# A change to a kernel

A Trainium2 kernel in raw Bass. Each change is traced through the code before it is run; then its result is given, and at the end why.

## The inputs

From the reference program:

~~~python
D_MODEL = 1024
BATCH = 1
SEQ = 256
DEPTH = 2
MEM_LEN = 256
N_EVEN = (DEPTH + 1) // 2
N_ODD = DEPTH // 2
EPS = 1e-6
NEG_BIG = -1e30
TINY = 1e-30
HGRN_HEADS = 4
HGRN_DK = 128
HGRN_DV = 128
HGRN_WIDTH = HGRN_HEADS * HGRN_DK
HGRN_CHUNK = 64
CONV_CH = D_MODEL - HGRN_WIDTH
CONV_WIDTH = 31
EVEN_IN = 4 * HGRN_WIDTH + 2 * CONV_CH
DA_HEADS = 8
DA_HEAD_DIM = 64
DA_VDIM = 2 * DA_HEAD_DIM
ODD_IN = 3 * DA_HEADS * 2 * DA_HEAD_DIM
Q_BLOCK = 128
REL_BUCKETS = 32
REL_MAX_DIST = 128
XA_HEADS = 4
XA_HEAD_DIM = D_MODEL // XA_HEADS
N_GROUPS = 4
EXPERTS_PER_GROUP = 4
N_EXPERTS = N_GROUPS * EXPERTS_PER_GROUP
TOP_K = 2
EXPERT_FF = 512
kernel_name = "hybrid_hgrn2_conv_diffattn_hmoe"
_drawn_inputs = setup_inputs
def setup_inputs(seed: int = 0) -> dict:
    key = jax.random.key(seed)
    ks = iter(jax.random.split(key, 40))
    nrm = lambda shape, scale: jax.random.normal(next(ks), shape, jnp.float32) * scale
    gain = lambda shape: 1.0 + nrm(shape, 0.05)
    D = D_MODEL
    return {
        "x": nrm((BATCH, SEQ, D), 1.0),
        "mem": nrm((BATCH, MEM_LEN, D), 1.0),
        "rel_bias": nrm((REL_BUCKETS, DA_HEADS), 0.5),
        "mem_norm_g": gain((D,)),
        "final_norm_g": gain((D,)),
        "hgrn_lb": nrm((N_EVEN, HGRN_WIDTH), 0.5),
        "norm_mix_g": gain((DEPTH, D)),
        "norm_xattn_g": gain((DEPTH, D)),
        "norm_ffn_g": gain((DEPTH, D)),
        "even_w_in": nrm((N_EVEN, D, EVEN_IN), D ** -0.5),
        "even_w_out": nrm((N_EVEN, HGRN_HEADS * HGRN_DV + CONV_CH, D), (HGRN_HEADS * HGRN_DV + CONV_CH) ** -0.5),
        "hgrn_norm_g": gain((N_EVEN, HGRN_DV)),
        "conv_dw": nrm((N_EVEN, CONV_WIDTH, CONV_CH), CONV_WIDTH ** -0.5),
        "conv_db": nrm((N_EVEN, CONV_CH), 0.02),
        "conv_ln_g": gain((N_EVEN, CONV_CH)),
        "conv_ln_b": nrm((N_EVEN, CONV_CH), 0.02),
        "odd_w_qkv": nrm((N_ODD, D, ODD_IN), D ** -0.5),
        "odd_w_out": nrm((N_ODD, DA_HEADS * DA_VDIM, D), (DA_HEADS * DA_VDIM) ** -0.5),
        "lam_q1": nrm((N_ODD, DA_HEAD_DIM), 0.1),
        "lam_k1": nrm((N_ODD, DA_HEAD_DIM), 0.1),
        "lam_q2": nrm((N_ODD, DA_HEAD_DIM), 0.1),
        "lam_k2": nrm((N_ODD, DA_HEAD_DIM), 0.1),
        "subln_g": gain((N_ODD, DA_VDIM)),
        "xa_wq": nrm((DEPTH, D, D), D ** -0.5),
        "xa_wkv": nrm((DEPTH, D, 2 * D), D ** -0.5),
        "xa_wo": nrm((DEPTH, D, D), D ** -0.5),
        "moe_w_grp": nrm((DEPTH, D, N_GROUPS), D ** -0.5),
        "moe_b_grp": nrm((DEPTH, N_GROUPS), 0.01),
        "moe_w_exp": nrm((DEPTH, D, N_EXPERTS), D ** -0.5),
        "moe_b_exp": nrm((DEPTH, N_EXPERTS), 0.01),
        "moe_w1": nrm((DEPTH, N_EXPERTS, D, EXPERT_FF), D ** -0.5),
        "moe_w3": nrm((DEPTH, N_EXPERTS, D, EXPERT_FF), D ** -0.5),
        "moe_w2": nrm((DEPTH, N_EXPERTS, EXPERT_FF, D), EXPERT_FF ** -0.5),
    }
def setup_inputs(seed=0):
    import zlib
    import numpy as np
    out = dict(_drawn_inputs(seed))
    spreads = {}
    factors = {'moe_b_grp': 3.312, 'moe_b_exp': 8.0}
    for name, (base, spread) in spreads.items():
        noise = np.random.default_rng([zlib.crc32(name.encode()), seed]).standard_normal(out[name].shape)
        drawn = base * np.exp(spread * noise) if base else spread * noise
        out[name] = __import__('jax').numpy.asarray(drawn.astype(out[name].dtype))
    for name, factor in factors.items():
        out[name] = (out[name] * factor).astype(out[name].dtype)
    return out
~~~

## The kernel

This version passes the check below. Parts that the changes do not touch are left out, as marked.

~~~python
import math
from contextlib import ExitStack
import numpy as np
import concourse.bass as bass
from concourse import mybir
F32 = mybir.dt.float32
I32 = mybir.dt.int32
R32 = mybir.dt.float32r
ALU = mybir.AluOpType
ACT = mybir.ActivationFunctionType
AX = mybir.AxisListType
P = 128
D, S, M = 1024, 256, 256
KD = D // P
# ... lines 15 to 33 left out
RELS = 32
LEVELS = 7
# ... lines 36 to 46 left out
MIXC = (LEVELS + 1) * P + HH * CONVW
EARLY = 256 + DH + BW
def t5_onehot():
    rel = 2 * P - 1 - np.arange(BW)
    n = np.maximum(rel, 0)
    half = RELS // 2
    nf = np.maximum(n, 1).astype(np.float32)
    large = half + (np.log(nf / half) / np.float32(math.log(128 / half)) * half).astype(np.int32)
    bucket = np.where(n < half, n, np.clip(large, 0, RELS - 1))
# ... lines 56 to 60 left out
def shape_constants():
# ... lines 62 to 68 left out
    for lev in range(1, LEVELS + 1):
        m = 2 ** (lev - 1)
# ... lines 71 to 74 left out
class Own:
# ... lines 76 to 79 left out
    def inc(self, ins, sem):
        self.n[sem.name] = self.n.get(sem.name, 0) + 1
        ins.then_inc(sem, 1)
        self.last = (sem, self.value(sem))
    def wait(self, back=0):
        self.eng.wait_ge(self.last[0], self.last[1] - back)
# ... lines 86 to 93 left out
def build(nc, a, out):
    ctx = ExitStack()
    with ctx:
# ... lines 97 to 100 left out
        def in_place_of(name, at, shape):
            return nc.alloc_sbuf_tensor_at(f"{name}_{at}_r", [P, *shape], R32, offset=offsets[name] + 4 * at)
# ... lines 103 to 108 left out
        memT = sb("memT", [P, KD, M])
        kmem = sb("kmem", [P, KD, M])
        vmem = sb("vmem", [P, TB, D])
        AR = 13432
        arena = sb("arena", [P, AR])
# ... lines 114 to 126 left out
        masks = mixc[:, 0:(LEVELS + 1) * P].rearrange("p (l t) -> p l t", t=P)
        dwT = mixc[:, (LEVELS + 1) * P:].rearrange("p (c j) -> p c j", j=CONVW)
# ... lines 129 to 149 left out
        pieces = {True: (in_place_of("kmem", 0, [PIECES, 512]), in_place_of("vmem", 0, [PIECES, 512])),
                  False: (in_place_of("arena", 1024, [PIECES, 512]), in_place_of("arena", 3072, [PIECES, 512]))}
        fgate = carve(0, [1024])
        logf = carve(1024, [1024])
        bcum = carve(2048, [1024])
        qh = carve(3072, [1024])
        kh = carve(4096, [1024])
# ... lines 157 to 160 left out
        Ebuf = [carve(1024, [1024]), carve(0, [1024])]
        Qt = [carve(9336, [1024]), carve(10360, [1024])]
        Kt = [carve(11384, [1024]), carve(12408, [1024])]
        scanmask = xs[:, 0, :]
# ... lines 165 to 206 left out
        r1 = [carve(7292 + 2 * i, [TB, 1]) for i in range(10)]
        gate = carve(7312, [TB, NE])
        rank = carve(7344, [TB, NE + 2])
        nx = carve(7382, [NE])
        cumx = carve(7414, [NE + 1])
        zeros = carve(7432, [512])
        fgain = carve(8192, [D])
        def bank(b):
            return ps[:, b, :]
        def pair(pj):
            b = 2 * (pj % 2)
# ... lines 218 to 224 stand in the diff
            lev_done lev_read cross_done cross_read o_done o_read o_sq oms_ready ort_ready on_ready
            ot_done ct_done cv_ready cr_ready cn_ready cb_done
            xsc_done xmax_ready xexp_ready xp_ready xpt_done xpt_read xo_done
            dsc_done dsc_read dmax_ready dexp_ready da_ready dat_done dat_read do_done do_read
            rl_done rexp_in rexp_ready member_ready rank_done table_ready
            psel_ready g_done hsel_used hsel_ready h_done sil_ready hid_ready t_done hturn_ready pturn_ready scatter_done y_done ysb_ready
            expert_done w13_free y_out
# ... lines 232 to 238 stand in the diff
         lev_done, lev_read, cross_done, cross_read, o_done, o_read, o_sq, oms_ready, ort_ready, on_ready,
         ot_done, ct_done, cv_ready, cr_ready, cn_ready, cb_done,
         xsc_done, xmax_ready, xexp_ready, xp_ready, xpt_done, xpt_read, xo_done,
         dsc_done, dsc_read, dmax_ready, dexp_ready, da_ready, dat_done, dat_read, do_done, do_read,
         rl_done, rexp_in, rexp_ready, member_ready, rank_done, table_ready,
         psel_ready, g_done, hsel_used, hsel_ready, h_done, sil_ready, hid_ready, t_done, hturn_ready, pturn_ready, scatter_done, y_done, ysb_ready,
         expert_done, w13_free, y_out,
         xp, xg, xh, xH, xsil, xhid, xT, xt, xY, xy, xdone, xstep) = (q[n] for n in names)
        XSTEPS = 4
        def col_unit(w, c, by_row):
# ... lines 249 to 269 left out
        def read_count(L, u):
            mine = [v for v in range(u + 1) if (v in DVE_UNITS) == (u in DVE_UNITS)]
            per = len(DVE_UNITS) if u in DVE_UNITS else PROJ - len(DVE_UNITS)
            return (proj_read_dve if u in DVE_UNITS else proj_read_act), L * per + len(mine)
# ... lines 274 to 276 left out
        def wait_source(eng, n, blk):
            if n == N_MIX0:
                eng.wait_ge(x_in, 16)
            elif n == N_MEM:
                eng.wait_ge(mem_in, 16)
            elif n in (N_XA0, N_FFN0, N_XA1, N_FFN1):
# ... lines 283 to 285 left out
        def norm_buffers(n):
            if n == N_MEM:
                return kmem[:, :, :].rearrange("p a b -> p (a b)").rearrange("p (b d) -> p b d", b=TB), vmem, memT
# ... lines 289 to 299 left out
        def wait_piece_used(eng, L, u, k):
# ... lines 301 to 303 left out
            if n < 0:
                return
            if k == KD - 1:
                L_, i_ = divmod(n, len(SPLIT))
                eng.wait_ge(proj_done, L_ * PROJ + SPLIT[i_] + 1)
            else:
                eng.wait_ge(piece_used, n * (KD - 1) + k + 1)
        def turn_lo(L, t_):
            return hTlo[L == 0 and t_ == T_MIX]
        def norm_turn(n):
# ... lines 314 to 320 stand in the diff
            sp.dma_start(x[:, :, :], a["x"][0].rearrange("(b p) d -> p b d", p=P)).then_inc(x_in, 16)
            sp.wait_ge(small_in, 16)
            for L in range(DEPTH):
                for u in range(PROJ):
                    if u >= SLOTS:
                        sp.wait_ge(proj_done, L * PROJ + u - SLOTS + 1)
                    elif L > 0:
                        e = NE - 2 + u // EU
                        if u % EU == EU - 1:
                            sp.wait_ge(expert_done, (L - 1) * EX_DONE + e + 2)
# ... lines 331 to 347 left out
                for j in range(2):
                    for r in range(EU):
                        sp.wait_ge(proj_done, L * PROJ + PROJ - SLOTS + EU * j + r + 1)
                        load_expert(j, j, r)
                with sp.Fori(1, NE // 2) as it:
                    for j in range(2):
                        for r in range(EU):
                            if r == 0:
                                sp.wait_ge(w13_free, it * 2 + (L * NE + j - 1))
                            elif r == 2:
                                sp.wait_ge(expert_done, it * 2 + (L * EX_DONE + j))
                            load_expert(it * 2 + j, j, r)
            for b in range(TB):
                sp.wait_ge(y_out, b + 1)
                sp.dma_start(out[0].rearrange("(b p) d -> p b d", p=P)[:, b, :], xs[:, b, :]).then_inc(out_done, 16)
            sp.wait_ge(out_done, 32)
        @block.gpsimd
# ... lines 365 to 370 stand in the diff
                        n, hi, lo = piece(L, u, k)
                        pool.wait_ge(piece_hi, n + 1)
# ... lines 373 to 382 stand in the diff
            own = Own(act)
            act.dma_start(small[:, :], a["small"]).then_inc(small_in, 16)
            act.dma_start(early, a["early"]).then_inc(early_in, 16)
            act.wait_ge(small_in, 16)
            act.dma_start(norm_buffers(N_MEM)[0], a["mem"][0].rearrange("(b p) d -> p b d", p=P)).then_inc(mem_in, 16)
            act.dma_start(mixc[:, :], a["mixc"]).then_inc(mixc_in, 16)
            act.wait_ge(t5_row, 1)
            own.inc(s.activation(t5stage, bank(4)[0:DH, 0:BW], ACT.Copy), t5_read)
            own.wait()
            act.dma_start(bias_dram.ap(), t5stage).then_inc(t5_stored, 16)
# ... lines 393 to 397 left out
            def norm(n):
                src, dst, _ = norm_buffers(n)
# ... lines 400 to 406 left out
            def split(L, u, half):
                for k in range(4 * half, 4 * half + 4):
                    n, hi, _ = piece(L, u, k)
# ... lines 410 to 412 left out
                    own.inc(s.activation(hi, ring[:, slot(L, u), k * 512:(k + 1) * 512], ACT.Copy), piece_hi)
            def turn_hi(src, b, scale=1.0):
                own.inc(s.activation(hThi[:, 2 * b:2 * b + 2, :], src, ACT.Copy, scale=scale), hi_ready)
            def norm_T(n):
                if norm_turn(n) is not None:
                    for k in range(KD):
                        if k % 2 == 0:
                            act.wait_ge(tr_done, 4 * n + k // 2 + 1)
                        own.inc(s.activation(hThi[:, k, :], bank(4 + k // 2)[:, (k % 2) * S:(k % 2 + 1) * S],
                                             ACT.Copy, scale=gains[:, n, k:k + 1]), hi_ready if k % 2 else act_step)
# ... lines 423 to 426 left out
                    own.inc(s.activation(norm_buffers(n)[2][:, k, :], bank(4 + k // 2)[:, (k % 2) * S:(k % 2 + 1) * S],
                                         ACT.Copy, scale=gains[:, n, k:k + 1]), hT_act)
            def read_unit(L, u, dst, func=ACT.Copy):
                act.wait_ge(proj_done, L * PROJ + u + 1)
                own.inc(s.activation(dst, pair(L * PROJ + u), func), proj_read_act)
            def read_unit_T(L, u, dst, func=ACT.Copy):
                act.wait_ge(proj_done, L * PROJ + u + 1)
                own.inc(s.activation(dst, pair(L * PROJ + u).rearrange("p a (f t) -> p (a f) t", f=2), func),
                        proj_read_act)
            def flat(v):
# ... lines 437 to 443 stand in the diff
                read_unit(0, 0, flat(cacc[:, :, :].rearrange("p a b -> p (a b)")), ACT.Sigmoid)
                norm_T(N_MEM)
                split(0, 1, 1)
                act.wait_ge(tr_done, 4 * (N_MEM + 1))
                split(0, 2, 0)
                read_unit_T(0, 1, upad[:, :, PAD:])
                constants()
                split(0, 2, 1)
                split(0, 3, 0)
                read_unit(0, 2, flat(fgate), ACT.Sigmoid)
                split(0, 3, 1)
                split(0, 4, 0)
                read_unit(0, 3, flat(qh), ACT.Silu)
                act.wait_ge(f_ready, 1)
                own.inc(s.activation(lntmp, lntmp, ACT.Ln), act_step)
                own.inc(s.activation(logf, logf, ACT.Ln), ln_ready)
                split(0, 4, 1)
                split(0, 5, 0)
                read_unit(0, 4, vh[:, :, :])
                split(0, 5, 1)
                level_exp(1)
# ... lines 465 to 484 stand in the diff
                for b in range(2):
                    turn_hi(bank(6 + b).rearrange("p (f t) -> p f t", f=2), b, vecs[:, R_HG:R_HG + 1])
                act.wait_ge(cv_ready, 1)
                own.inc(s.activation(crt, cve, ACT.Sqrt), cr_ready)
                for c in range(HH):
                    if c % 2 == 0:
                        act.wait_ge(cb_done, c // 2 + 1)
                    own.inc(s.activation(csilu[:, c, :], bank(4 + c // 2)[:, (c % 2) * S:(c % 2 + 1) * S], ACT.Silu,
                                         bias=vecs[:, R_LNB + c:R_LNB + c + 1],
                                         scale=vecs[:, R_LNG + c:R_LNG + c + 1]), cs_ready)
# ... lines 495 to 503 left out
            def read_memory(u):
                if u < 8:
                    read_unit_T(1, u, kmem[:, 4 * (u - 6):4 * (u - 5), :])
                else:
                    read_unit(1, u, vmem[:, :, 512 * (u - 8):512 * (u - 7)])
            def mixer1():
                act.wait_ge(t5_stored, 16)
                act.dma_start(biasrev, bass.AP(bias_dram, 0, [[1, P], [BW, DH], [1, 2 * P]])).then_inc(t5_in, 16)
                for u in range(4):
                    split(1, u, 1)
                    split(1, u + 1, 0)
                    act.wait_ge(proj_done, PROJ + u + 1)
                    dst = (qd if u < 2 else kd)[:, 4 * (u % 2):4 * (u % 2) + 4, :]
                    own.inc(s.activation(dst, pair(PROJ + u).rearrange("p a (f t) -> p (a f) t", f=2), ACT.Copy,
                                         scale=0.125 if u < 2 else 1.0), proj_read_act)
# ... lines 519 to 522 left out
                read_unit(1, 4, vd[:, :, 0:512])
                split(1, 5, 1)
                read_unit(1, 5, vd[:, :, 512:1024])
# ... lines 526 to 556 left out
            def cross_attention(L):
                split(L, 12, 1)
                split(L, 13, 0)
                read_unit_T(L, 12, qx[:, 0:4, :])
                split(L, 13, 1)
                read_unit_T(L, 13, qx[:, 4:8, :])
# ... lines 563 to 580 left out
            def moe(L):
                if L == DEPTH - 1:
                    act.dma_start(fgain, a["final_norm_g"].unsqueeze(0).broadcast_to([P, D])).then_inc(fgain_in, 16)
# ... lines 584 to 589 left out
                per = {sil_ready: 2, act_step: 2, ysb_ready: 2}
                with act.Fori(0, NE // 2) as it:
                    own.enter(it, per)
                    for j in range(2):
# ... lines 594 to 596 left out
                        own.inc(s.activation(ysb[j][0:64, :], bank(5)[0:64, :], ACT.Copy), act_step)
# ... lines 598 to 628 left out
        def _(dve):
            v = nc.vector
            own = Own(dve)
            def step(ins, sem_=None):
                own.inc(ins, dve_step if sem_ is None else sem_)
                own.wait()
            def constants():
                lbv = vecs[:, R_LB:R_LB + 4]
                dve.wait_ge(small_in, 16)
                step(v.tensor_tensor(lbz, lbv, lbv, ALU.subtract), lb_zero)
                dve.wait_ge(early_in, 16)
                for i in range(2):
                    own.inc(v.tensor_tensor_reduce(lamrow[:, 2 * i, :], lamrow[:, 2 * i, :], lamrow[:, 2 * i + 1, :],
                                                   1.0, 0.0, ALU.mult, ALU.add, lam2[:, i:i + 1]), lam_dot)
# ... lines 643 to 645 left out
                step(v.tensor_tensor(lb, lbp, lbp, ALU.subtract))
                step(v.tensor_scalar(oml, lb, -1.0, 1.0, ALU.mult, ALU.add))
                step(v.tensor_scalar(sub, vecs[:, R_SUB:R_SUB + 1], 1.0 - LAM_INIT, None, ALU.mult))
                dve.wait_ge(lam_exp, 1)
                step(v.tensor_tensor(lamd, lamexp[:, 1:2], lamexp[:, 0:1], ALU.subtract))
                step(v.memset(lamv[:, 0:2], 1.0))
                for i in range(2):
                    step(v.tensor_scalar(lamv[:, 2 + i:3 + i], lamd, LAM_INIT, None, ALU.subtract))
            def norm(n):
                src, dst, _ = norm_buffers(n)
                wait_source(dve, n, 1)
                step(v.tensor_tensor_reduce(dst[:, 1, :], src[:, 1, :], src[:, 1, :], 1.0, 0.0, ALU.mult, ALU.add,
                                            ss[:, 1:2]))
                dve.wait_ge(sq_act, n + 1)
                own.inc(v.tensor_scalar(ms, ss, 1.0 / D, EPS, ALU.mult, ALU.add), ms_ready)
# ... lines 661 to 663 left out
            def turn_lo_part(L, t_, b, src, gain=None, waits=True):
                if waits:
                    dve.wait_ge(hi_ready, 4 * (4 * L + t_) + b + 1)
                for k in range(2):
                    lo, hi = turn_lo(L, t_)[:, 2 * b + k, :], hThi[:, 2 * b + k, :].bitcast(F32)
                    done = lo_ready if k else dve_step
                    if gain is None:
                        own.inc(v.tensor_tensor(lo, src[:, k * S:(k + 1) * S], hi, ALU.subtract), done)
                    else:
                        own.inc(v.scalar_tensor_tensor(out=lo, in0=src[:, k * S:(k + 1) * S], scalar=gain(k), in1=hi,
                                                       op0=ALU.mult, op1=ALU.subtract), done)
            def norm_T(n):
# ... lines 676 to 685 left out
                own.wait()
            def add_unit(L, u):
                h = (u % 2) * 512
                dve.wait_ge(proj_done, L * PROJ + u + 1)
                step(v.tensor_tensor(x[:, :, h:h + 512], x[:, :, h:h + 512], pair(L * PROJ + u), ALU.add), proj_read_dve)
            def head_norm(o, osq, nh, blocks):
                n = nh * TB
                dve.wait_ge(o_sq, blocks)
                step(v.tensor_reduce(oss[:, 0:n], osq.rearrange("p b (h c) -> p (b h) c", c=P), AX.X, ALU.add))
                own.inc(v.tensor_scalar(oms[:, 0:n], oss[:, 0:n], 1.0 / P, EPS, ALU.mult, ALU.add), oms_ready)
                dve.wait_ge(ort_ready, blocks)
                step(v.reciprocal(ors[:, 0:n], ort[:, 0:n]))
            def forget():
                wait_read(dve, 0, 2)
                for h in range(HH):
                    own.inc(v.tensor_scalar(fgate[:, h * S:(h + 1) * S], fgate[:, h * S:(h + 1) * S],
                                            oml[:, h:h + 1], lb[:, h:h + 1], ALU.mult, ALU.add), dve_step)
                own.wait()
                step(v.tensor_scalar(lntmp, fgate, 1e-30, LN_SPLIT, ALU.max, ALU.mult))
                own.inc(v.tensor_scalar(logf, fgate, 1.0 / LN_SPLIT, None, ALU.max), dve_step)
                step(v.tensor_scalar(lntmp, lntmp, 1.0, None, ALU.min), f_ready)
                own.inc(v.tensor_scalar(kh, fgate, -1.0, 1.0, ALU.mult, ALU.add), k_ready)
                step(v.memset(scanmask, 1.0))
# ... lines 709 to 740 stand in the diff
                    mk = masks[:, lev:lev + 1, :].to_broadcast([P, 8, P])
                    dve.wait_ge(lev_done, lev + 1)
                    if lev == 0:
                        step(v.tensor_tensor(scoresT, src, mk, ALU.mult), lev_read)
                    else:
                        t_ = lntmp.rearrange("p (n t) -> p n t", t=P)
                        step(v.tensor_tensor(t_, src, mk, ALU.mult), lev_read)
                        step(v.tensor_tensor(scoresT, scoresT, t_, ALU.add))
                taps = iter(range(CONVW))
                def tap():
                    j = next(taps, None)
                    if j is None:
                        return
                    for c in range(HH):
                        w = dwT[:, c, j:j + 1]
                        if j == 0:
                            ins = v.tensor_scalar(cacc[:, c, :], upad[:, c, 0:S], w, vecs[:, R_DB + c:R_DB + c + 1],
                                                  ALU.mult, ALU.add)
                        else:
                            ins = v.scalar_tensor_tensor(out=cacc[:, c, :], in0=upad[:, c, j:j + S], scalar=w,
                                                         in1=cacc[:, c, :], op0=ALU.mult, op1=ALU.add)
# ... lines 762 to 767 stand in the diff
                dve.wait_ge(mixc_in, 16)
# ... lines 769 to 781 stand in the diff
                        tap()
                take(LEVELS - 1)
                mul(LEVELS + 1)
                take(LEVELS)
                dve.wait_ge(cross_done, 1)
                step(v.tensor_copy(crossT[:, :, :], bank(4).rearrange("p (n t) -> p n t", t=P)), cross_read)
                for _ in range(CONVW):
                    tap()
                head_norm(ohsq, ohsq, HH, 1)
                o_ = oh[:, :, :].rearrange("p b (h c) -> p (b h) c", c=P)
                step(v.tensor_tensor(o_, o_, ors[:, 0:8].unsqueeze(2).to_broadcast([P, 8, P]), ALU.mult))
                step(v.tensor_tensor(oh[:, :, :], oh[:, :, :], gh[:, :, :], ALU.mult), on_ready)
                dve.wait_ge(ct_done, 1)
                for b_ in range(TB):
                    own.inc(v.bn_stats(bn[:, 6 * b_:6 * b_ + 6], bank(4 + b_)), dve_step)
                own.wait()
                for b_ in range(TB):
                    own.inc(v.bn_aggr(mv[:, 2 * b_:2 * b_ + 2], bn[:, 6 * b_:6 * b_ + 6]), dve_step)
                own.wait()
                own.inc(v.tensor_scalar(cve, mv.rearrange("p (b t) -> p b t", t=2)[:, :, 1], EPS, None, ALU.add), cv_ready)
                dve.wait_ge(cr_ready, 1)
                step(v.reciprocal(crs, crt))
                for b_ in range(TB):
                    own.inc(v.tensor_scalar(cnorm[:, b_, :], bank(4 + b_), mv[:, 2 * b_:2 * b_ + 1], crs[:, b_:b_ + 1],
                                            ALU.subtract, ALU.mult), cn_ready)
# ... lines 807 to 812 left out
            def mixer1():
                def front(j):
# ... lines 815 to 818 left out
                    for m in range(2):
                        step(v.tensor_tensor(sD[i][:, m, :, 0:nk], sc[:, m, :, 0:nk],
                                             biasd[:, 2 * hp:2 * hp + 2, 2 * P - nk:2 * P], ALU.add), dsc_read)
                    own.inc(v.tensor_reduce(dmx[:, 4 * i:4 * i + 4].rearrange("p (m h) -> p m h", m=2),
                                            sD[i][:, :, :, 0:nk], AX.X, ALU.max, negate=True), dmax_ready)
                def back(j):
# ... lines 825 to 830 left out
                    own.inc(v.tensor_tensor(sD[i][:, 1, :, 0:nk], sD[i][:, 1, :, 0:nk],
                                            rc[:, 2:4].unsqueeze(2).to_broadcast([P, 2, nk]), ALU.mult), dve_step)
                    own.wait()
                    for h in range(2):
                        own.inc(v.scalar_tensor_tensor(out=sD[i][:, 0, h, 0:nk], in0=sD[i][:, 0, h, 0:nk],
                                                       scalar=rc[:, h:h + 1], in1=sD[i][:, 1, h, 0:nk],
                                                       op0=ALU.mult, op1=ALU.add), da_ready)
# ... lines 838 to 845 left out
                own.wait()
                head_norm(od, odsq, DH, 2)
                for b_ in range(TB):
                    o_ = od[:, b_, :].rearrange("p (h c) -> p h c", c=P)
                    own.inc(v.tensor_tensor(o_, o_, ors[:, 8 * b_:8 * b_ + 8].unsqueeze(2).to_broadcast([P, 8, P]),
# ... lines 851 to 856 left out
            def cross_attention(L):
# ... lines 858 to 863 left out
                for c in range(4):
                    dve.wait_ge(xexp_ready, 8 * L + 2 * c + 2)
                    step(v.reciprocal(xrc[:, 2 * c:2 * c + 2], xsum[:, 2 * c:2 * c + 2]))
                    own.inc(v.tensor_tensor(px[:, c, :, :], px[:, c, :, :],
                                            xrc[:, 2 * c:2 * c + 2].unsqueeze(2).to_broadcast([P, 2, M]), ALU.mult), xp_ready)
# ... lines 869 to 872 left out
            def moe(L):
                n = N_FFN0 if L == 0 else N_FFN1
                norm_T(n)
                own.inc(v.memset(zeros, 0.0), dve_step)
                for b_ in (*pturn, ysb[0]):
                    own.inc(v.memset(b_, 0.0), dve_step)
                own.inc(v.memset(ysb[1], 0.0), ysb_ready)
                own.inc(v.memset(rank[:, :, NE:], -1.0), dve_step)
# ... lines 881 to 884 left out
                def build_psel(e):
                    for b_ in range(TB):
                        for j in range(2):
                            last = b_ == TB - 1 and j == 1
                            own.inc(v.tensor_scalar(psel[:, b_, j * CAP:(j + 1) * CAP], iota[:, 0:CAP],
                                                    at(rank, b_, e + j), None, ALU.is_equal),
                                    psel_ready if last else dve_step)
                tie2 = ties.unsqueeze(1).to_broadcast([P, TB, NE])
                tie4 = ties[:, NE - NG:].unsqueeze(1).to_broadcast([P, TB, NG])
                g4, e16 = lg[:, :, 0:NG], lg[:, :, NG:]
                wide4 = lambda c: c.to_broadcast([P, TB, NG])
                wide = lambda c: c.to_broadcast([P, TB, NE])
                dve.wait_ge(rl_done, L + 1)
                step(v.tensor_tensor(lg, ps[:, 0:TB, 0:NG + NE],
                                     rbias[L].unsqueeze(1).to_broadcast([P, TB, NG + NE]), ALU.add))
                step(v.tensor_reduce(r1[0], g4, AX.X, ALU.max))
                step(v.tensor_tensor(r4[0], g4, wide4(r1[0]), ALU.subtract), rexp_in)
# ... lines 902 to 905 left out
                step(v.tensor_tensor(r16[0].rearrange("p b (g e) -> p b g e", g=NG), e16.rearrange("p b (g e) -> p b g e", g=NG),
                                     r4[2].unsqueeze(3).to_broadcast([P, TB, NG, EPG]), ALU.add))
# ... lines 908 to 912 left out
                step(v.scalar_tensor_tensor(out=r16[4], in0=r16[3], scalar=-2 * BIG, in1=r16[0], op0=ALU.mult, op1=ALU.add))
                step(v.tensor_reduce(r1[6], r16[4], AX.X, ALU.max))
                step(v.tensor_tensor(r1[7], r1[6], r1[4], ALU.subtract), rexp_in)
# ... lines 916 to 919 left out
                step(v.tensor_tensor(r16[1], r16[3], r16[5], ALU.add), member_ready)
                dve.wait_ge(rexp_ready, 2 * L + 2)
                step(v.tensor_reduce(r1[2], r4[1], AX.X, ALU.add))
                step(v.reciprocal(r1[3], r1[2]))
                step(v.tensor_scalar(r1[9], r1[8], 1.0, None, ALU.add))
# ... lines 925 to 929 left out
                step(v.tensor_tensor(gate, r16[6], r16[7], ALU.add))
                dve.wait_ge(rank_done, L + 1)
                rk = rank[:, :, 0:NE]
                step(v.tensor_scalar(rk, bank(5)[:, 0:TB * NE].rearrange("p (b e) -> p b e", b=TB), 1.0, None, ALU.add))
                step(v.tensor_tensor(rk, rk, r16[1], ALU.mult))
                step(v.tensor_scalar(rk, rk, 1.0, None, ALU.subtract))
# ... lines 936 to 938 left out
                step(v.tensor_tensor(cnt, r16[1][:, 0, :], r16[1][:, 1, :], ALU.add))
                step(v.tensor_scalar(nx, cnt, float(CAP), None, ALU.is_gt))
                for i in range(2, S // CAP):
                    step(v.tensor_scalar(cumx[:, 0:NE], cnt, float(CAP * i), None, ALU.is_gt))
                    step(v.tensor_tensor(nx, nx, cumx[:, 0:NE], ALU.add))
                step(v.tensor_copy(cumx[:, 0:1], xcarry))
                step(v.tensor_tensor_scan(cumx[:, 1:NE + 1], ones[:, 0:NE], nx, xcarry, ALU.mult, ALU.add))
                step(v.tensor_copy(xcarry, cumx[:, NE:NE + 1]))
                step(v.tensor_copy(xtab[:, :], cumx), table_ready)
                def build_pgate(e, o):
                    for b_ in range(TB):
                        for j in range(2):
                            at_ = (j ^ o) * CAP
                            own.inc(v.tensor_scalar(pgate[o][:, b_, at_:at_ + CAP], iota[:, 0:CAP], at(rank, b_, e + j),
                                                    at(gate, b_, e + j), ALU.is_equal, ALU.mult), dve_step)
                def take_gather(half, g, at_=6):
                    dve.wait_ge(g_done, g)
                    own.inc(v.tensor_tensor(hsel[:, 4 * half:4 * half + 4, :], bank(at_).rearrange("p (k t) -> p k t", t=P),
                                            gains[:, n, 4 * half:4 * half + 4].unsqueeze(2).to_broadcast([P, 4, P]),
# ... lines 958 to 961 left out
                own.wait()
                per = {dve_step: 3 + 8, psel_ready: 1, hid_ready: 2, hturn_ready: 2, pturn_ready: 2, hsel_ready: 2}
# ... lines 964 to 987 left out
                for b_ in range(TB):
                    own.inc(v.tensor_tensor(x[:, b_, :].rearrange("p (c n) -> p c n", c=2),
                                            x[:, b_, :].rearrange("p (c n) -> p c n", c=2),
                                            ps[:, 2 * b_:2 * b_ + 2, :], ALU.add), x_new)
                own.wait()
            def further(e, n):
                x0, x1 = rounds(v, e)
                with dve.If(x1 > x0):
                    with dve.Fori(x0, x1) as X:
                        own.wait()
# ... lines 998 to 1000 left out
                        v.tensor_scalar(r_, r_, float(CAP), None, ALU.subtract).then_inc(xstep, 1)
# ... lines 1002 to 1010 left out
                        v.tensor_tensor(hselx, bank(4).rearrange("p (k t) -> p k t", k=KD),
                                        gains[:, n, :].unsqueeze(2).to_broadcast([P, KD, CAP]), ALU.mult).then_inc(xh, 1)
# ... lines 1013 to 1035 left out
            dve.wait_ge(fgain_in, 16)
# ... lines 1037 to 1040 left out
        def _(pe):
# ... lines 1042 to 1045 left out
            def norm_T(n):
# ... lines 1047 to 1049 left out
                if n == N_MEM:
                    pe.wait_ge(lo_ready, 4)
# ... lines 1052 to 1063 left out
            def split_unit(L, u, t_, transposed, first=False):
# ... lines 1065 to 1069 left out
                for k in range(KD):
                    n, w_hi, w_lo = piece(L, u, k)
                    if first and k % 2 == 0:
                        pe.wait_ge(lo_ready, 4 * (4 * L + t_) + k // 2 + 1)
                    pe.wait_ge(piece_lo, n + 1)
# ... lines 1075 to 1082 left out
                    ins.then_inc(piece_used if k < KD - 1 else proj_done, 1)
            def unit(L, u, src, transposed, part=None):
                pj = L * PROJ + u
                if pj >= 2:
                    wait_read(pe, *divmod(pj - 2, PROJ))
                pe.wait_ge(landed[slot(L, u)], arrival(L, u))
                w = ring[:, slot(L, u), :].rearrange("p (k n) -> p k n", k=KD)
                dst = pair(pj)
                if transposed:
                    for f in range(4) if part is None else (2 * part, 2 * part + 1):
                        for k in range(KD):
                            ins = t.matmul(dst[:, f // 2, (f % 2) * S:(f % 2 + 1) * S], w[:, k, f * P:(f + 1) * P],
                                           src[:, k, :], start=(k == 0), stop=(k == KD - 1))
                else:
                    for b in range(TB) if part is None else (part,):
                        for k in range(KD):
                            ins = t.matmul(dst[:, b, :], src[:, k, b * P:(b + 1) * P], w[:, k, :],
                                           start=(k == 0), stop=(k == KD - 1))
                if part != 0:
                    ins.then_inc(proj_done, 1)
            def mixer0():
                def level(lev):
                    if lev == 0:
                        kk, qq = kh, qh
                        pe.wait_ge(k_ready, 1)
                        wait_read(pe, 0, 3)
# ... lines 1109 to 1114 stand in the diff
                            ins = t.matmul(bank(4)[:, h * P:(h + 1) * P], kk[:, h * S:h * S + P],
                                           qq[:, h * S + P:(h + 1) * S], start=True, stop=True)
                        ins.then_inc(cross_done, 1)
                        return
                    if lev >= 2:
                        pe.wait_ge(lev_read, lev - 1)
                    for i in range(8):
                        at = i * P
                        ins = t.matmul(bank(4 + 2 * (lev % 2) + i // 4)[:, (i % 4) * P:(i % 4 + 1) * P],
                                       kk[:, at:at + P], qq[:, at:at + P], start=True, stop=True)
                    ins.then_inc(lev_done, 1)
                split_unit(0, 0, T_MIX, True, True)
                norm_T(N_MEM)
                for u in range(1, 4):
                    split_unit(0, u, T_MIX, True)
                wait_hT(N_MEM)
# ... lines 1131 to 1147 stand in the diff
                pe.wait_ge(cross_read, 1)
                for h in range(HH):
                    hv = slice(h * P, (h + 1) * P)
                    t.matmul(bank(4)[:, hv], scoresT[:, 2 * h, :], vh[:, 0, hv], start=True, stop=True)
                for h in range(HH):
                    hv = slice(h * P, (h + 1) * P)
                    t.matmul(bank(5)[:, hv], scoresT[:, 2 * h + 1, :], vh[:, 1, hv], start=True, stop=False)
                    ins = t.matmul(bank(5)[:, hv], crossT[:, h, :], vh[:, 0, hv], start=False, stop=True)
                ins.then_inc(o_done, 1)
                pe.wait_ge(conv_done, HH)
                pe.wait_ge(o_read, 1)
                for b in range(TB):
# ... lines 1160 to 1165 stand in the diff
                        at = (h % 2) * S + b * P
                        ins = t.transpose(bank(6 + h // 2)[:, at:at + P], oh[:, b, h * P:(h + 1) * P], ident)
                ins.then_inc(ot_done, 1)
                pe.wait_ge(cn_ready, TB)
                for c in range(HH):
                    for b in range(TB):
                        at = (c % 2) * S + b * P
                        ins = t.transpose(bank(4 + c // 2)[:, at:at + P], cnorm[:, b, c * P:(c + 1) * P], ident)
                    if c % 2 == 1:
                        ins.then_inc(cb_done, 1)
                split_unit(0, 10, T_OUT, False, True)
                split_unit(0, 11, T_OUT, False)
            def mixer1():
# ... lines 1179 to 1201 left out
                for j in range(DH):
                    hp, i = j // 2, j % 2
                    if j + 1 < DH:
                        scores(j + 1)
                        unit(1, 6 + j // 2, memT, j < 4, part=i)
# ... lines 1207 to 1224 left out
                unit(1, 9, memT, False, part=1)
# ... lines 1226 to 1235 left out
            def cross_attention(L):
# ... lines 1237 to 1242 left out
                for c in range(4):
                    i, hp = c // 2, c % 2
                    for j in range(2):
                        for k in range(2):
                            f = 2 * (2 * hp + j) + k
                            ins = t.matmul(bank(4 + c)[:, j * M:(j + 1) * M], qx[:, f, i * P:(i + 1) * P],
                                           kmem[:, f, :], start=(k == 0), stop=(k == 1))
# ... lines 1250 to 1258 left out
                for f in range(KD):
                    for m in range(2):
                        ins = t.matmul(bank(4 + f // 2)[:, (f % 2) * S:(f % 2 + 1) * S], vmem[:, m, f * P:(f + 1) * P],
# ... lines 1262 to 1266 left out
            def moe(L):
# ... lines 1268 to 1284 left out
                def gather(half, ks=range(4), to=6):
                    for k in (4 * half + k_ for k_ in ks):
# ... lines 1287 to 1315 left out
                def second(j, hidden, dst, swap, done):
                    pe.wait_ge(landed[slot(L, PROJ + EU * j + 2)], where(j, 2))
                    w = ring[:, slot(L, PROJ + EU * j + 2), :].rearrange("p (c m n) -> p c m n", c=2, m=2)
                    for c in range(2):
                        for m in range(2):
                            at = m * P + c * CAP
                            for o in range(2):
                                half = slice(64 * (o ^ swap), 64 * (o ^ swap) + 64)
                                ins = t.matmul(dst[half, :], hidden[:, at:at + CAP],
# ... lines 1325 to 1346 left out
                with pe.Fori(0, NE // 2) as it:
                    for j in range(2):
# ... lines 1349 to 1374 left out
                        with pe.If(x1 > x0):
                            with pe.Fori(x0, x1) as X:
# ... lines 1377 to 1390 left out
                                for b in range(TB):
                                    for o in range(2):
                                        half = slice(64 * o, 64 * o + 64)
                                        ins = t.matmul(bank(2 * b + o), tsbx[half, b * P:(b + 1) * P], ysbx[half, :],
# ... lines 1395 to 1448 left out
~~~

## The check

Each version is built for the chip and then run in the instruction-level simulator with its race detector on. The run must end, and the outputs must be finite and agree with the reference within bounds. A version can fail by a data race, a semaphore race, a deadlock, NaN or inf, wrong values, a read of memory that it has not written, or a refusal by the build. The simulator fills memory that was never written with NaN and refuses most reads of bytes that still belong to an earlier tile.

## Change 1, to the kernel above

~~~diff
--- before.py
+++ after.py
@@ -218,7 +218,7 @@
             return ps[:, b:b + 2, :]
         landed = [sem(f"landed{i}") for i in range(SLOTS)]
         names = """x_in mem_in small_in mixc_in early_in t5_stored t5_in
-            fgain_in out_done piece_hi piece_lo piece_used hi_ready lo_ready qk_zero proj_done proj_read_act proj_read_dve act_step dve_step upad_zero
+            fgain_in out_done piece_hi piece_lo piece_used hi_ready lo_ready b_ready kt_zero kt_ready proj_done proj_read_act proj_read_dve act_step dve_step upad_zero
             t5_row t5_read t5_turned t5_ready lb_zero lb_exp lam_dot lam_exp
             sq_act ms_ready rt_ready rs_ready xs_act xs_dve tr_done cs_ready hT_act hT_dve x_new
             f_ready ln_ready k_ready conv_done arg_ready exp_ready lev_ready
@@ -232,7 +232,7 @@
             xp xg xh xH xsil xhid xT xt xY xy xdone xstep""".split()
         q = {n: sem(n) for n in names}
         (x_in, mem_in, small_in, mixc_in, early_in, t5_stored, t5_in,
-         fgain_in, out_done, piece_hi, piece_lo, piece_used, hi_ready, lo_ready, qk_zero, proj_done, proj_read_act, proj_read_dve, act_step, dve_step, upad_zero,
+         fgain_in, out_done, piece_hi, piece_lo, piece_used, hi_ready, lo_ready, b_ready, kt_zero, kt_ready, proj_done, proj_read_act, proj_read_dve, act_step, dve_step, upad_zero,
          t5_row, t5_read, t5_turned, t5_ready, lb_zero, lb_exp, lam_dot, lam_exp,
          sq_act, ms_ready, rt_ready, rs_ready, xs_act, xs_dve, tr_done, cs_ready, hT_act, hT_dve, x_new,
          f_ready, ln_ready, k_ready, conv_done, arg_ready, exp_ready, lev_ready,
@@ -314,7 +314,11 @@
             return {N_MIX0: (0, T_MIX), N_XA0: (0, T_XA), N_MIX1: (1, T_MIX), N_XA1: (1, T_XA)}.get(n)
         def plain_turns(n):
             return sum(norm_turn(m) is None for m in range(n + 1))
-        TAPS_BEFORE, TAPS_PER_LEVEL = 8, 3
+        def halves(b_, lev):
+            m = 2 ** (lev - 1)
+            w = b_.rearrange("p (n s m) -> p n s m", s=2, m=m)
+            return w[:, :, 0, :], w[:, :, 1, :], m
+        TAPS_BEFORE, TAPS_AFTER, TAPS_PER_LEVEL = 8, 9, 3
         block = ctx.enter_context(nc.Block())
         @block.sync
         def _(sp):
@@ -365,6 +369,30 @@
         def _(pool):
             g_ = nc.gpsimd
             g_.memset(upad[:, :, 0:PAD], 0.0).then_inc(upad_zero, 1)
+            def args(lev):
+                if lev == 1:
+                    pool.wait_ge(b_ready, 1)
+                elif lev > 2:
+                    pool.wait_ge(lev_ready, lev - 2)
+                    pool.wait_ge(kt_ready, lev - 2)
+                b0, b1, m = halves(bcum, lev)
+                e0, e1, _ = halves(Ebuf[lev % 2], lev)
+                ref = b0[:, :, m - 1:m].to_broadcast([P, 512 // m, m])
+                g_.tensor_tensor(e0, ref, b0, ALU.subtract).then_inc(arg_ready, 1)
+                if m < P:
+                    ins = g_.tensor_tensor(e1, b1, ref, ALU.subtract)
+                else:
+                    ins = g_.tensor_copy(e1, b1)
+                ins.then_inc(arg_ready, 1)
+            def weigh_k(lev):
+                pool.wait_ge(exp_ready, lev)
+                if lev == 1:
+                    pool.wait_ge(k_ready, 1)
+                    pool.wait_ge(kt_zero, 2)
+                else:
+                    pool.wait_ge(lev_done, lev - 1)
+                g_.tensor_tensor(halves(Kt[lev % 2], lev)[0], halves(kh, lev)[0], halves(Ebuf[lev % 2], lev)[0],
+                                 ALU.mult).then_inc(kt_ready, 1)
             for L in range(DEPTH):
                 for u in SPLIT:
                     for k in range(KD):
@@ -373,10 +401,11 @@
                         g_.tensor_tensor(lo, ring[:, slot(L, u), k * 512:(k + 1) * 512], hi.bitcast(F32),
                                          ALU.subtract).then_inc(piece_lo, 1)
                     if (L, u) == (0, 5):
-                        pool.wait_ge(t5_stored, 16)
-                        pool.wait_ge(proj_done, 6)
-                        for b_ in (*Qt, *Kt):
-                            g_.memset(b_, 0.0).then_inc(qk_zero, 1)
+                        for lev in range(1, LEVELS + 2):
+                            args(lev)
+                            if lev > 1:
+                                weigh_k(lev - 1)
+                        weigh_k(LEVELS + 1)
         @block.scalar
         def _(act):
             s = nc.scalar
@@ -437,7 +466,7 @@
                 return v.rearrange("p (a b) -> p a b", a=2)
             def mixer0():
                 def level_exp(lev):
-                    act.wait_ge(arg_ready, lev)
+                    act.wait_ge(arg_ready, 2 * lev)
                     own.inc(s.activation(Ebuf[lev % 2], Ebuf[lev % 2], ACT.Exp), exp_ready)
                 split(0, 0, 1)
                 split(0, 1, 0)
@@ -465,20 +494,20 @@
                 level_exp(2)
                 read_unit(0, 5, gh[:, :, :], ACT.Sigmoid)
                 level_exp(3)
+                read_unit_T(0, 6, kmem[:, 0:4, :])
                 level_exp(4)
-                read_unit_T(0, 6, kmem[:, 0:4, :])
                 level_exp(5)
                 read_unit_T(0, 7, kmem[:, 4:8, :])
                 level_exp(6)
+                level_exp(7)
                 read_unit(0, 8, vmem[:, :, 0:512])
-                level_exp(7)
-                read_unit(0, 9, vmem[:, :, 512:1024])
                 level_exp(8)
                 act.wait_ge(o_done, 1)
                 own.inc(s.activation(oh[:, :, :], ps[:, 4:6, :], ACT.Copy), o_read)
                 own.wait()
                 own.inc(s.activation(ohsq[:, :, :], oh[:, :, :], ACT.Square), o_sq)
                 split(0, 10, 0)
+                read_unit(0, 9, vmem[:, :, 512:1024])
                 act.wait_ge(oms_ready, 1)
                 own.inc(s.activation(ort[:, 0:8], oms[:, 0:8], ACT.Sqrt), ort_ready)
                 act.wait_ge(ot_done, 1)
@@ -709,32 +738,15 @@
                 step(v.memset(scanmask.rearrange("p (a b) -> p a b", b=P)[:, :, 0:1], 0.0))
                 dve.wait_ge(ln_ready, 1)
                 step(v.tensor_tensor(logf, logf, lntmp, ALU.add))
-                step(v.tensor_tensor_scan(bcum, scanmask, logf, 0.0, ALU.mult, ALU.add))
+                step(v.tensor_tensor_scan(bcum, scanmask, logf, 0.0, ALU.mult, ALU.add), b_ready)
             def mixer0():
-                def halves(b_, lev):
-                    m = 2 ** (lev - 1)
-                    w = b_.rearrange("p (n s m) -> p n s m", s=2, m=m)
-                    return w[:, :, 0, :], w[:, :, 1, :], m
-                def args(lev):
-                    b0, b1, m = halves(bcum, lev)
-                    e0, e1, _ = halves(Ebuf[lev % 2], lev)
-                    ref = b0[:, :, m - 1:m].to_broadcast([P, 512 // m, m])
-                    own.inc(v.tensor_tensor(e0, ref, b0, ALU.subtract), dve_step)
-                    if m < P:
-                        ins = v.tensor_tensor(e1, b1, ref, ALU.subtract)
-                    else:
-                        ins = v.tensor_copy(e1, b1)
-                    step(ins, arg_ready)
                 def mul(lev):
-                    q0_, q1_, _ = halves(Qt[lev % 2], lev)
-                    k0_, k1_, _ = halves(Kt[lev % 2], lev)
-                    e0, e1, _ = halves(Ebuf[lev % 2], lev)
                     dve.wait_ge(exp_ready, lev)
                     if lev == 1:
                         wait_read(dve, 0, 3)
-                        dve.wait_ge(qk_zero, 4)
-                    own.inc(v.tensor_tensor(q1_, halves(qh, lev)[1], e1, ALU.mult), dve_step)
-                    step(v.tensor_tensor(k0_, halves(kh, lev)[0], e0, ALU.mult), lev_ready)
+                        dve.wait_ge(proj_done, 6)
+                    step(v.tensor_tensor(halves(Qt[lev % 2], lev)[1], halves(qh, lev)[1], halves(Ebuf[lev % 2], lev)[1],
+                                         ALU.mult), lev_ready)
                 def take(lev):
                     b_ = 4 + 2 * (lev % 2)
                     src = ps[:, b_:b_ + 2, :].rearrange("p a (n t) -> p (a n) t", t=P)
@@ -762,6 +774,9 @@
                         own.inc(ins, conv_done if j == CONVW - 1 else dve_step)
                     own.wait()
                 constants()
+                dve.wait_ge(t5_stored, 16)
+                for b_ in Kt:
+                    own.inc(v.memset(b_, 0.0), kt_zero)
                 wait_read(dve, 0, 1)
                 step(v.tensor_tensor(upad[:, :, PAD:], upad[:, :, PAD:], cacc[:, :, :], ALU.mult))
                 dve.wait_ge(upad_zero, 1)
@@ -769,13 +784,10 @@
                 for _ in range(TAPS_BEFORE):
                     tap()
                 forget()
-                args(1)
-                args(2)
-                for _ in range(TAPS_BEFORE):
+                for _ in range(TAPS_AFTER):
                     tap()
                 mul(1)
                 for lev in range(3, LEVELS + 2):
-                    args(lev)
                     take(lev - 3)
                     mul(lev - 1)
                     for _ in range(TAPS_PER_LEVEL):
@@ -1109,6 +1121,7 @@
                     else:
                         kk, qq = Kt[lev % 2], Qt[lev % 2]
                         pe.wait_ge(lev_ready, lev)
+                        pe.wait_ge(kt_ready, lev)
                     if lev == LEVELS + 1:
                         pe.wait_ge(lev_read, LEVELS)
                         for h in range(HH):
@@ -1131,17 +1144,9 @@
                 split_unit(0, 4, T_MIX, False)
                 level(0)
                 split_unit(0, 5, T_MIX, False)
-                level(1)
-                level(2)
-                unit(0, 6, memT, True)
-                level(3)
-                unit(0, 7, memT, True)
-                level(4)
-                unit(0, 8, memT, False)
-                level(5)
-                unit(0, 9, memT, False)
-                level(6)
-                level(7)
+                for half in range(7):
+                    unit(0, 6 + half // 2, memT, half < 4, part=half % 2)
+                    level(half + 1)
                 level(8)
                 wait_read(pe, 0, 4)
                 pe.wait_ge(lev_read, LEVELS + 1)
@@ -1160,6 +1165,7 @@
                     for c in range(HH):
                         ins = t.transpose(bank(4 + b)[:, c * P:(c + 1) * P], cacc[:, c, b * P:(b + 1) * P], ident)
                 ins.then_inc(ct_done, 1)
+                unit(0, 9, memT, False, part=1)
                 pe.wait_ge(on_ready, 1)
                 for h in range(HH):
                     for b in range(TB):
~~~

### Trace

**Step 1. The hunks.**
- Names (two hunks): `qk_zero` goes; `b_ready`, `kt_zero`, `kt_ready` come.
- `halves` becomes shared; `TAPS_AFTER` = 9.
- Pool gains `args` (reads `bcum`, writes `Ebuf`, two `arg_ready` increments) and `weigh_k` (writes half 0 of `Kt`).
- Pool after unit (0, 5): the memsets of `Qt` and `Kt` go, with their waits on `t5_stored` and `proj_done` 6; the level loop comes in.
- ACT: `level_exp` waits for `2 * lev`; the reads of units 6, 8, 9 move.
- DVE: the scan increments `b_ready`; `mul` writes only half 1 of `Qt` and waits `proj_done` 6.
- DVE: memsets of `Kt` after `t5_stored`.
- DVE: `args` calls removed.
- PE: `level` also waits `kt_ready`.
- PE: units 6 to 9 run in halves between levels; `unit(0, 9, ..., part=1)` follows `ct_done`.

**Step 2. Who writes `Qt` before its first read?**
`Qt = [carve(9336, [1024]), carve(10360, [1024])]`. The removed block ran `for b_ in (*Qt, *Kt): g_.memset(b_, 0.0)`. The new block runs `for b_ in Kt:` only. The printed write to `Qt` that remains is `halves(Qt[lev % 2], lev)[1]`.

Level 1: m = 1, the view is `p n s m` with n = 512, s = 2. `mul(1)` writes the odd columns of `Qt[1]`, arena elements 10361, 10363, ... 11383. PE's `level(1)` takes `kk, qq = Kt[1], Qt[1]` and reads `qq[:, at:at + P]` for at = 0, 128, ... 896, which is all 1024 columns. The even columns, elements 10360, 10362, ..., have no writer under the name `Qt`.

Level 2: m = 2, `mul(2)` writes columns 2, 3, 6, 7, ... of `Qt[0]`. The matmul also reads columns 0, 1, 4, 5.

**Step 3. Does another buffer cover those bytes earlier?**
The printed carves before level 1 are the `pieces[False]` views (1024 upward and 3072 upward), `fgate`, `logf`, `bcum`, `qh`, `kh` (ending at 5120). `fgain` covers 8192 to 9215 and is loaded only in the last layer. None reaches 9336. The removed wait on `t5_stored` suggests that `t5stage` or a relative lies somewhere under `Qt` or `Kt`. ACT writes it as `bank(4)[0:DH, 0:BW]`, that is 8 partitions only, so it cannot fill 128 partitions. The removed wait on `proj_done` 6, now kept in `mul(1)` before the first `Qt` write and absent from the `Kt` memsets, suggests that an operand of units 0 to 5 lies under `Qt`. `turn_lo` returns `hTlo[L == 0 and t_ == T_MIX]`, a separate copy for exactly those units. `hThi` is filled as 8 × 256 = 2048 elements per partition, and `lo` has the same shape. `Qt[0]` and `Qt[1]` together span 9336 to 11383, which is 2048 elements. The sizes agree. The placing of `hTlo` is in lines left out, so the overlap is an inference from these counts and from the kept wait.

**Step 4. What the matmul makes of those columns.**
The output is `kk.T @ qq`: column t of the output depends only on column t of `qq`. A stale column of `Qt` spoils one output column of the bank and nothing else. `take(lev)` then computes `v.tensor_tensor(t_, src, mk, ALU.mult)` with `masks[:, lev]`.

Does the mask have to remove such columns already? Trace the old code at level 3: `Qt[1]`, m = 4, the write covers columns 4 to 7 of each group of 8. Columns 1 and 3 still hold the level 1 products, nonzero. `Kt[1]` likewise keeps column 4 and 6 from level 1. A correct result therefore needs the level mask to be zero on first-half query columns, so finite leftovers are multiplied by zero. The memset served only to make the never-rewritten columns finite and written. If `turn_lo_part` filled all 2048 elements (b = 0 to 3, k = 0, 1, 128 partitions) with finite residuals, the products are finite and vanish. If nothing lies there, the read at level 1 is of unwritten memory.

Level 8: m = 128. The cross matmul reads `kk[:, h*S:h*S+P]` and `qq[:, h*S+P:(h+1)*S]`, exactly the halves just written.

**Step 5. The `Kt` memsets, now without `proj_done` 6.**
`Kt` spans 11384 to 13431, and `AR` = 13432. The memsets follow `dve.wait_ge(t5_stored, 16)`. `t5_stored` needs `t5_row` from PE; its position in PE's stream is left out, but ACT waits for it before its first norm, so it precedes anything that depends on DVE's `mixer0`. `weigh_k(1)` waits `kt_zero` 2, both memsets; `weigh_k(2)` is issued behind that wait. Whether an operand of units 0 to 5 also lies under `Kt` is not printed.

**Step 6. `Ebuf` on Pool.**
`args(1)` writes `Ebuf[1]` = `fgate` bytes after `b_ready`. Every DVE reader of `fgate` precedes `step(memset(scanmask...))` and the scan; compute increments of that queue are chained by `step` waits, and the Trainium skill ("PSUM — Partial Sum Buffer") gives the VectorE queue as strict FIFO. `args(2)` writes `Ebuf[0]` = `logf` bytes, whose last reader is the scan itself, behind the same wait. These bytes are also `pieces[False]`; all pieces of unit 5 have been subtracted by Pool, and DVE wrote `logf` there earlier than this point in the old flow, so units 3 to 5 evidently use the `kmem`/`vmem` set.

`args(3)` waits `lev_ready` 1 and `kt_ready` 1, the two readers of `Ebuf[1]` after the exp. `args(8)` waits 6 and 6. Operands are SBUF, fp32, no PSUM.

`arg_ready` ≥ 2·lev: two increments per level from one engine; level 1 needs 2, level 8 needs 16. `args(2)` follows `args(1)` without a wait, so the count relies on Pool's queue completing in order; each Q7 core is FIFO and an instruction completes when all eight finish, so 2 means both level 1 writes.

**Step 7. `Kt` and `Qt` reuse.**
`weigh_k(lev)` waits `lev_done` ≥ lev − 1. Level j raises it to j + 1, so this means level lev − 2 has finished, the last reader of that buffer. `mul(lev-1)` follows `take(lev-3)`, which waits `lev_done` ≥ lev − 2, covering level lev − 3.

**Step 8. Cycles and banks.**
Pool: a1 a2 w1 a3 w2 ... a8 w7 w8. PE: 6a L1 6b L2 7a L3 7b L4 8a L5 8b L6 9a L7 L8. ACT: e1 e2 r5 e3 r6 e4 e5 r7 e6 e7 r8 e8.
- 6a needs r4; 7a needs r5; 8a needs r6; 9a needs r7. All precede in ACT.
- r6 needs 6b, after L1 (w1, `mul(1)`). e3 needs only `mul(1)` and w1.
- r7 needs L3, which needs w3 and `mul(3)`; e5 needs the same.
- e7 needs w5 (L3) and `mul(5)` (L3 done). r8 needs L5. e8 needs w6, `mul(6)`.
- r9 needs 9b after `ct_done`, which needs `conv_done` and `o_read`. DVE drains the taps before `head_norm`, with no wait on later ACT work.

Units use banks 0 to 3, levels 4 to 7. Unit 10 takes pair 0, read by r8. `proj_done` counts once per unit, in order. One open point: `split(0, 10, 0)` precedes r9 into `vmem[:, :, 512:1024]`; which piece set unit 10 uses is left out, and `mixer1` places units 6 to 9 at L = 1, pointing to the arena set for unit 10.

**Step 9. Weighing.**
No cycle or miscount was found. The riskiest access is PE's read of the unwritten halves of `Qt` at levels 1 and 2. It closes if `hTlo[True]` lies there, which the 2048-element match and `dve.wait_ge(proj_done, 6)` in `mul(1)` indicate, and the mask removes finite leftovers. Otherwise the read is refused or NaN spreads. The forecast is a pass, with an unwritten read as the chief alternative.

Verdict before the run: it passes the check (chance of passing: 60 in 100).

### Result

The version read memory that it had not written, or went out of bounds.

~~~text
RuntimeError: Attempt to read data for sbuf tensor arena (id: 13) accessed memory that's potentially conflicting with
  - arena_9336_r_50 (line 102, 
~~~

## Trying a fix

The message, cut after "line 102,", refuses a read of `arena` because its bytes may still belong to `arena_9336_r_50`, a view made by `in_place_of` at arena element 9336, where `Qt[0]` also starts. The change removed the `Qt` memsets. `mul(1)` now writes only odd columns of `Qt[1]`, and `mul(2)` only second halves of `Qt[0]`, while `level(1)` and `level(2)` read all 1024 columns. The rest still belongs to the earlier view, likely `hTlo[True]`, 2048 elements ending at 11384. Step 4 counts finite leftovers as enough; the refusal concerns ownership, so finite values do not help. Both `Qt` buffers need a full write through `arena` after unit 5's matmuls and before `mul(1)`. DVE already waits there for `proj_done` 6. `Kt` keeps its memsets, and `args` fills both halves of `Ebuf`.

~~~diff
--- before.py
+++ after.py
@@ -746,4 +746,6 @@
                         wait_read(dve, 0, 3)
                         dve.wait_ge(proj_done, 6)
+                        for b_ in Qt:
+                            step(v.memset(b_, 0.0))
                     step(v.tensor_tensor(halves(Qt[lev % 2], lev)[1], halves(qh, lev)[1], halves(Ebuf[lev % 2], lev)[1],
                                          ALU.mult), lev_ready)
~~~

Both `Qt` buffers are wholly written after the wait for `proj_done` 6, and `step` orders each memset before the products. PE reaches them through `lev_ready`, so no semaphore is added; `Own` counts the two extra `dve_step` increments. No space is added. What remains is a second fault hidden by the early stop: the earlier `Kt` memsets, or the later reads of units 8 and 9 against left-out buffers. The printed waits cover these, so a pass is likely. Chance of passing: 84 in 100.

The patched version passed the check.

The patched version passes, so the lost `Qt` memsets were the fault the run hit and no second one showed in the simulator; it was not run on a chip. The patch cures that fault and gives up one part of the change: `Qt` is zeroed again, now on DVE inside `mul(1)`, ahead of its product, with a wait after each memset. That `hTlo[True]` lies there remains a guess at left-out lines, marked likely. The try asks for more than the rule needs with "a full write" before `mul(1)`: only the columns that `mul(1)` and `mul(2)` leave out need another write, before levels 1 and 2 read them. Its "The printed waits cover these" also goes too far, since some of the buffers concerned are placed, and the piece set of unit 10 is chosen, in left-out lines.

## Why change 1 failed

The deciding rule comes from the check and the message: most reads through `arena`, a matmul's included, are refused for bytes last written under another tensor until these are rewritten through it, finite or not. In the first passing kernel the Pool memsets did that rewriting, behind `proj_done` 6, and `mul` waited for them with `qk_zero` 4.

Chip harm is not settled. Finite leftovers vanish if the masks of levels 1 to 7 are zero on those columns, which is likely, but the masks are left out and this was not run. If the leftovers are finite and the masks are zero there, the patch changes no output and only satisfies the check.

The trace in hindsight. Steps 2 and 3 found the place: "The even columns, elements 10360, 10362, ..., have no writer under the name `Qt`", and an earlier operand likely under 9336, which the message bears out. Step 4's "the products are finite and vanish" may hold of the values, but it does not decide whether the read is allowed. Step 9 went wrong with "It closes if `hTlo[True]` lies there", which assumed that a write under any name makes a read acceptable, as does step 4's "The memset served only to make the never-rewritten columns finite and written".

The printed `nc.alloc_sbuf_tensor_at(f"{name}_{at}_r", ...)` shows that overlays are separate tensors, and the check refuses most reads of bytes that still belong to an earlier tile. With an overlay allocated in that way, as the message shows here, both branches of step 9 fail: the overlay gives a foreign owner, and no earlier write gives unwritten bytes.

The open points, the `Kt` memsets without `proj_done` 6 and `split(0, 10, 0)` before the read of unit 9, stand in the patched version too, and the simulator did not object.

To carry over. When a change drops a memset of a buffer that is later written in part and read whole, list the elements with no writer through the tensor that is read. If a separate tensor placed over it with `alloc_sbuf_tensor_at` wrote them last, the simulator refuses most reads of them, a matmul's included, even where a mask would cancel the values.
